# A change to a kernel

A Trainium2 kernel in raw Bass. Each change is traced through the code before it is run; then its result is given, and at the end why.

## The inputs

From the reference program:

~~~python
D_MODEL = 1024
BATCH = 1
SEQ = 256
DEPTH = 1
CHUNK = 64
N_HEADS_A = 4
HEAD_DIM_A = 64
WIDTH_A = N_HEADS_A * 2 * HEAD_DIM_A
Q_BLOCK = 128
N_HEADS_B = 8
HEAD_DIM_B = 64
WIDTH_B = N_HEADS_B * HEAD_DIM_B
N_PREV_CHUNKS = 8
REL_CLIP = 128
IN_COLS = 3 * WIDTH_A + 3 * WIDTH_B + 2 * D_MODEL
N_EXPERTS = 32
TOP_K = 4
D_FF = 1024
SWIGLU_ALPHA = 1.702
SWIGLU_LIMIT = 7.0
EXPERT_BLOCK = 128
DEEPNORM_ALPHA = (2 * DEPTH) ** 0.25
DEEPNORM_BETA = (8 * DEPTH) ** -0.25
LN_EPS = 1e-5
DEPTH_2 = 2
CONV_DIM = D_MODEL // 2
CONV_WIDTH = 3
HG_HEADS = 4
HG_DK = 128
HG_DV = (D_MODEL // 2) // HG_HEADS
HG_FDIM = HG_HEADS * HG_DK
HG_WIDTH = HG_HEADS * HG_DV
SB_HEADS = 16
SB_HEAD_DIM = D_MODEL // SB_HEADS
SB_WIDTH = SB_HEADS * SB_HEAD_DIM
D_FF_2 = 4 * D_MODEL
N_EVEN = (DEPTH_2 + 1) // 2
N_ODD = DEPTH_2 // 2
AB_IN = 3 * CONV_DIM + 2 * HG_FDIM + 2 * HG_WIDTH
AB_MIX = CONV_DIM + HG_WIDTH
EPS = 1e-6
_drawn_inputs = setup_inputs
def setup_inputs(seed=0):
    out = dict(first_inputs(seed))
    for name, value in second_inputs(seed + 1).items():
        if name != "x":
            out[name + "_2"] = value
    return out
def setup_inputs(seed=0):
    import zlib
    import numpy as np
    out = dict(_drawn_inputs(seed))
    spreads = {}
    factors = {'b_gate': 8.0,
     'lambda_q1': 24.707,
     'lambda_k1': 3.845,
     'lambda_q2': 4.682,
     'lambda_k2': 6.963,
     'subln_w': 5.234,
     'rel_bias': 8.0,
     'w_branch_b': 2.9,
     'b_router': 8.0,
     'b_exp_in': 8.0,
     'b_exp_out': 8.0,
     'norm_mix_2': 4.687,
     'norm_mlp_2': 23.16,
     'hg_norm_2': 64.0,
     'lb_logits_2': 7.597,
     'q_norm_2': 200.0,
     'k_norm_2': 200.0,
     'w_qkv_2': 8.0,
     'w_out_c_2': 8.0}
    for name, (base, spread) in spreads.items():
        noise = np.random.default_rng([zlib.crc32(name.encode()), seed]).standard_normal(out[name].shape)
        drawn = base * np.exp(spread * noise) if base else spread * noise
        out[name] = __import__('jax').numpy.asarray(drawn.astype(out[name].dtype))
    for name, factor in factors.items():
        out[name] = (out[name] * factor).astype(out[name].dtype)
    return out
~~~

## The kernel

This version passes the check below. Parts that the changes do not touch are left out, as marked.

~~~python
import math
from contextlib import ExitStack
import concourse.bass as bass
import concourse.mybir as mybir
F32 = mybir.dt.float32
F32R = mybir.dt.float32r
I32 = mybir.dt.int32
ALU = mybir.AluOpType
ACT = mybir.ActivationFunctionType
AX = mybir.AxisListType.X
ds = bass.ds
P = 128
D = 1024
S = 256
TT = S // P
KT = D // P
COLS = 512
CK = 4
RING = 4
# ... lines 20 to 35 left out
class Core:
# ... lines 37 to 43 left out
    def sem(self, name):
        return self.ctx.enter_context(self.nc.semaphore(name))
class Stream:
    def __init__(self, c, name, slots):
        self.slots = slots
        self.arrived = [c.sem(f"{name}arrived{s}") for s in range(len(slots))]
# ... lines 50 to 82 left out
def make(nc, ctx, dram):
# ... lines 84 to 96 left out
    c.psum = ctx.enter_context(nc.psum_tensor("banks", [P, 8, COLS], F32))
    c.bank = [c.psum[:, b, :] for b in range(8)]
    c.arrived = [c.sem(f"arrived{s}") for s in range(RING)]
    c.high_ready = c.sem("high_ready")
    c.low_ready = c.sem("low_ready")
# ... lines 102 to 121 left out
def load_chunk(c, sp, n, slot, src, whole=False):
    if not isinstance(n, int) or n >= RING:
        sp.wait_ge(c.used if whole else c.low_ready, n - RING + 1)
    sp.dma_start(c.raw[:, slot], src).then_inc(c.arrived[slot], 16)
def split_high(c, act, n, lap, slot):
    act.wait_ge(c.arrived[slot], lap * 16)
    if not isinstance(n, int) or n >= RING:
        act.wait_ge(c.used, n - RING + 1)
    act.activation(c.wh[:, slot], c.raw[:, slot], ACT.Copy).then_inc(c.high_ready, 1)
def split_low(c, dve, n, slot):
    dve.wait_ge(c.high_ready, n + 1)
    dve.tensor_tensor(c.wl[:, slot], c.raw[:, slot], c.wh[:, slot].bitcast(F32),
                      ALU.subtract).then_inc(c.low_ready, 1)
FOR_COLUMNS = ((0, 0), (0, 1), (1, 0), (0, 2), (1, 1), (1, 2), (0, 3), (1, 3))
FOR_ROWS = tuple((m, b) for m in range(TT) for b in range(KT // 2))
BOTH_TILES = tuple(max(FOR_COLUMNS.index((m, b)) for m in range(TT)) + 1 for b in range(KT // 2))
def split_low_half(c, dve, n, h, done):
    rows = slice(h * CK // 2, (h + 1) * CK // 2)
    dve.wait_ge(c.high_ready, n + 1)
    dve.tensor_tensor(c.wl[:, n % RING, rows], c.raw[:, n % RING, rows], c.wh[:, n % RING, rows].bitcast(F32),
                      ALU.subtract).then_inc(done, 1)
def multiply_by_tiles(c, pe, n, k0, first_banks, last_banks, xh=None, xl=None):
    xh, xl = xh or c.xth, xl or c.xtl
    for m in range(TT):
        toks = slice(m * P, m * P + P)
        for chunk, banks in ((n, first_banks), (n + 1, last_banks)):
            pe.wait_ge(c.low_ready, chunk + 1)
# ... lines 149 to 153 left out
def multiply_rows(c, pe, n, slot, k0, banks, first, last, xh=None, xl=None, long=False, turn=None,
                  ks=range(CK)):
    xh, xl = xh or c.xth, xl or c.xtl
    pe.wait_ge(c.low_ready, n + 1)
    for k in ks:
        if turn is not None and k % 2 == 0:
            pe.wait_ge(c.xl_ready, turn + (k0 + k) // 2 + 1)
# ... lines 161 to 167 left out
        mm.then_inc(c.used, 1)
def multiply_tile(c, pe, n, slot, k0, bank, m, first, done=None, last=True, turn=None):
    pe.wait_ge(c.low_ready, n + 1)
    toks = slice(m * P, m * P + P)
    for k in range(CK):
        if turn is not None and k % 2 == 0:
            pe.wait_ge(c.xl_ready, turn + FOR_ROWS.index((m, (k0 + k) // 2)) + 1)
        for j, (x, w) in enumerate(((c.xth, c.wh), (c.xth, c.wl), (c.xtl, c.wh))):
            mm = pe.matmul(bank[:, :], x[:, k0 + k, toks], w[:, slot, k], start=first and k == 0 and j == 0,
                           stop=last and k == CK - 1 and j == 2, skip_group_check=True)
    if done is not None:
# ... lines 179 to 185 stand in the diff
        if turn is not None and k % 2 == 0:
            pe.wait_ge(c.xl_ready, turn + ready[(k0 + k) // 2])
        for b in range(COLS // P):
            out = banks[b // 2][:, (b % 2) * S:(b % 2) * S + S]
            cols = slice(b * P, b * P + P)
            for j, (w, x) in enumerate(((c.wh, xh), (c.wh, xl), (c.wl, xh))):
                mm = pe.matmul(out, w[:, slot, k, cols], x[:, k0 + k, :],
                               start=first and k == 0 and j == 0 and b % 2 == 0,
                               stop=last and k == CK - 1 and j == 2, skip_group_check=True)
    mm.then_inc(c.used, 1)
def linked(c, dve, ins):
# ... lines 197 to 204 left out
def layer_norm_dve(c, dve, v, x, gain, shift):
# ... lines 206 to 214 left out
    for m in range(TT):
        last = dve.scalar_tensor_tensor(x[:, m], x[:, m], c.mv[:, m, 0:1], gain, ALU.subtract, ALU.mult)
    linked(c, dve, last)
    dve.wait_ge(c.rs_ready, v + 1)
    for m in range(TT):
        last = dve.scalar_tensor_tensor(x[:, m], x[:, m], c.rs[:, m:m + 1], shift, ALU.mult, ALU.add)
# ... lines 221 to 228 left out
def turn_columns_pe(c, pe, x, at, banks, kt=4):
    for k in range(kt):
        for m in range(TT):
            t = pe.transpose(banks[k // 2][:, (k % 2) * S + m * P:(k % 2) * S + m * P + P],
                             x[:, m, (at + k) * P:(at + k) * P + P], c.ident[:, :])
        if k % 2:
            t.then_inc(c.turned, 1)
def turn_act(c, act, v, banks, kt=KT, at=0):
    for b in range(kt // 2):
        act.wait_ge(c.turned, v + b + 1)
        act.activation(c.xth[:, at + 2 * b:at + 2 * b + 2, :], banks[b][:, :].rearrange("p (k s) -> p k s", k=2),
                       ACT.Copy).then_inc(c.xh_ready, 1)
def turn_dve(c, dve, v, banks, kt=KT, at=0):
    for b in range(kt // 2):
        dve.wait_ge(c.xh_ready, v + b + 1)
        part = slice(at + 2 * b, at + 2 * b + 2)
# ... lines 245 to 254 left out
        self.layer, self.first, self.count, self.bank = layer, first, count, bank
        self.chunks = PANEL * count
        self.W = c.chunk
# ... lines 258 to 271 left out
def mod_chunk(c, pe, part, j):
# ... lines 273 to 275 left out
    pe.wait_ge(c.arrived[n % RING], (n // RING + 1) * 16)
# ... lines 277 to 328 left out
def phase_in(c):
    nc, d = c.nc, c.dram
    W = c.chunk
    panels = 10
    after = panels * 2
    w_in = d["w_in"][0]
    c.qka = c.sb("qka", [P, 2, 4, S], ctx=c.mix)
    c.at = c.sb("at", [P, 2, 512], ctx=c.mix)
    c.lam_in = c.at[:, 0, 0:4 * DA].rearrange("p (i j n) -> p i j n", i=2, j=2)
    c.subln = c.sb("subln", [P, 128], ctx=c.mix)
    c.lam = c.sb("lam", [P, 4], ctx=c.mix)
    prod = c.at[:, 0, 256:256 + 2 * DA].rearrange("p (j n) -> p j n", j=2)
# ... lines 341 to 344 left out
    lam_step = c.sem("lam_step")
    rel_rows = nc.dram_tensor("rel_rows", [HB, 512], F32).ap()
    x_loaded = [c.sem(f"x_loaded{m}") for m in range(TT)]
    bias_loaded = c.sem("bias_loaded")
    rel_stored = c.sem("rel_stored")
    c.rel_loaded = c.sem("rel_loaded")
    pool_step = c.sem("pool_step")
    c.bias_ready = c.sem("bias_ready")
    c.small_loaded = c.sem("small_loaded")
    norm_loaded = c.sem("norm_loaded")
    gate_loaded = c.sem("gate_loaded")
# ... lines 356 to 361 stand in the diff
    outs = [c.qka[:, 0], c.qka[:, 1], c.va, c.qkb[:, 0], c.qkb[:, 1], c.vb]
    given_loaded = [c.sem(f"given_loaded{i}") for i in range(2)]
    c.given_taken = c.sem("given_taken")
    given_added = c.sem("given_added")
    selector = c.mod_cols[:, 1, 0:PANELS - 1 + GROUP]
    given_sums = [c.at[:, m] for m in range(2)]
    def given_last(p):
        return sum(GIVEN_IN[0:p + 1])
    with ExitStack() as local, nc.Block() as block:
        with ExitStack() as early:
            given_rows = [c.sb("given0", [P, CK, COLS], ctx=early)]
# ... lines 373 to 376 left out
        rel_wide = c.at[0:HB, 1, :]
# ... lines 378 to 380 left out
        in_rows = gain[0:2 * KT, 0:P]
        in_cols = c.mod_cols[:, 0, 0:2 * KT]
        @block.sync
        def _(sp):
            for j, name in enumerate(("ln_in_g", "ln_in_b")):
                sp.dma_start(gain[j * KT:j * KT + KT, 0:P], d[name].rearrange("(k p) -> k p", p=P)
                             ).then_inc(norm_loaded, 16)
            for m in range(TT):
                sp.dma_start(c.x[:, m], d["x"][0, m * P:m * P + P, :]).then_inc(x_loaded[m], 16)
            def norm_columns(j, l):
                with nc.allow_non_contiguous_dma(reason="1024 numbers, once"):
# ... lines 392 to 404 stand in the diff
                if n == RING:
                    norm_columns(0, 0)
                load_chunk(c, sp, W + n, n % RING, rows_cols(w_in, n % 2 * 512, n // 2 * COLS))
            for n in range(LOADED, after + RING):
                if n % 2 == 0 and n // 2 - 2 < panels:
                    p = n // 2 - 2
                    for i in range(given_last(p - 1), given_last(p)):
                        if i == 0:
                            sp.wait_ge(normed, TT + 1)
                        elif i == 1:
                            sp.wait_ge(c.bias_ready, 2)
# ... lines 416 to 423 left out
        def _(pool):
# ... lines 425 to 431 left out
                steps += 1
                ins.then_inc(pool_step, 1)
                pool.wait_ge(pool_step, steps)
            pool.memset(c.silu[:, :, :], 0.0).then_inc(silu_zero, 1)
            pool.memset(selector, 0.0).then_inc(silu_zero, 1)
            pool.wait_ge(silu_zero, 2)
            pool.memset(selector[:, PANELS - 1:PANELS], 1.0).then_inc(silu_zero, 1)
            pool.wait_ge(bias_loaded, 16)
            lo, hi = S - 1 - CLIP, S - 1 + CLIP
            pool.tensor_copy(rel_wide[:, 0:lo], rel_wide[:, lo:lo + 1].to_broadcast([HB, lo]))
            done(pool.tensor_copy(rel_wide[:, hi + 1:512], rel_wide[:, hi:hi + 1].to_broadcast([HB, 511 - hi])))
# ... lines 443 to 448 stand in the diff
                                                              ap=[[1, P], [1, S]])).then_inc(c.rel_loaded, 16)
            done(pool.memset(mask[:, :, :], 0.0))
            for m in range(TT):
                done(pool.memset(mask[0:CHUNK, m, m * P + CHUNK:S], NEG))
                if m < TT - 1:
                    done(pool.memset(mask[CHUNK:P, m, m * P + P:S], NEG))
            done(pool.iota(dist[:, :, :], pattern=[[P, TT], [-1, S]], base=0, channel_multiplier=1,
                           allow_small_or_imprecise_dtypes=True))
            done(pool.tensor_scalar(away[:, :, :], dist[:, :, :], -1.0, None, ALU.mult))
            for t, sign in ((dist, 1), (away, -1)):
                done(pool.affine_select(out=t[:, :, :], in_=t[:, :, :], compare_op=ALU.is_ge, fill=0.0, base=0,
# ... lines 460 to 500 left out
        def _(dve):
            for m in range(TT):
                dve.wait_ge(x_loaded[m], 16)
                for h in range(2):
                    st = dve.bn_stats(c.stats[:, m, h, :], c.x[:, m, h * 512:h * 512 + 512])
            linked(c, dve, st)
            for m in range(TT):
                agg = dve.bn_aggr(c.mv[:, m, :], c.stats[:, m].rearrange("p a b -> p (a b)"))
            linked(c, dve, agg)
            linked(c, dve, dve.tensor_scalar(c.rv[:, :], c.mv[:, :, 1], EPS_LN, None, ALU.add))
            dve.wait_ge(cols_turned, 1)
            dve.tensor_copy(in_cols[:, :], c.bank[0][:, 0:2 * KT])
            dve.reciprocal(c.rv[:, :], c.rv[:, :]).then_inc(c.rv_ready, 1)
            dve.wait_ge(c.rs_ready, 1)
# ... lines 515 to 522 stand in the diff
                part = slice(2 * b, 2 * b + 2)
                whole = shift[:, b % 2 * COLS:b % 2 * COLS + COLS].rearrange("p (k s) -> p k s", k=2)
                for k in (2 * b, 2 * b + 1):
                    x = dve.tensor_scalar(whole[:, k % 2], c.bank[4 + b][:, k % 2 * S:k % 2 * S + S],
                                          in_cols[:, k:k + 1], in_cols[:, KT + k:KT + k + 1], ALU.mult, ALU.add)
                linked(c, dve, x)
                dve.tensor_tensor(c.xtl[:, part, :], whole, c.xth[:, part, :].bitcast(F32),
                                  ALU.subtract).then_inc(c.xl_ready, 1)
            def given_chunk(i):
                m, h = i // PANEL, i % PANEL
                dve.wait_ge(given_loaded[i % 2], 16 * (i // 2 + 1))
# ... lines 534 to 549 left out
            for p in range(panels):
                for n in range(2 * p + AHEAD, min(2 * p + AHEAD + 2, after)):
                    split_low(c, dve, W + n, n % RING)
# ... lines 553 to 579 left out
                for b in range(2):
                    if kinds[p] == "T":
# ... lines 582 to 587 left out
                    else:
                        g = slice((p - 6) * COLS, (p - 5) * COLS)
                        last = dve.tensor_tensor(c.gates[:, b, g], banks[b][:, :], c.gates[:, TT - 1, g], ALU.add)
# ... lines 591 to 595 left out
        def _(pe):
            pe.wait_ge(ident_step, 2)
            pe.wait_ge(norm_loaded, 32)
            pe.transpose(c.bank[0][:, 0:2 * KT], in_rows, c.ident[0:2 * KT, 0:2 * KT]).then_inc(cols_turned, 1)
            for m in range(TT):
                pe.wait_ge(normed, m + 1)
                for k in range(KT):
                    t = pe.transpose(c.bank[4 + k // 2][:, (k % 2) * S + m * P:(k % 2) * S + m * P + P],
                                     c.x[:, m, k * P:k * P + P], c.ident[:, :])
                    if m == TT - 1 and k % 2:
                        t.then_inc(c.turned, 1)
            for p in range(panels):
                if p >= 2:
# ... lines 609 to 617 stand in the diff
                        pe.wait_ge(silu_zero, 3)
                    pe.matmul(c.bank[7][0:GROUP, :], selector[:, PANELS - 1 - m:PANELS - 1 - m + GROUP], given_sums[m % 2],
                              start=m == 0, stop=False, skip_group_check=True).then_inc(given_added, 1)
    c.chunk += after
FIRST_MOD = PANELS
ATTENDED = 2 * HA + HB
def phase_attend(c):
    nc, d = c.nc, c.dram
    units = ATTENDED
    diff = 2 * HA
    scored = c.unit_scored = c.sem("scored")
# ... lines 629 to 641 left out
    with ExitStack() as local:
# ... lines 643 to 645 left out
        at = c.at
# ... lines 647 to 654 left out
        W, after = part.W, part.chunks - GIVEN
# ... lines 656 to 665 left out
        def _(pe):
            def scores(u):
# ... lines 668 to 671 left out
                for j in range(2):
                    half = slice(j * 64, j * 64 + 64)
                    out = c.bank[2 * (u % 2) + j][:, 0:S]
                    mm = pe.matmul(out, qk[half, 0, h, m * P:m * P + P], qk[half, 1, h, :],
# ... lines 676 to 686 left out
            def mix(u):
# ... lines 688 to 691 left out
                for j in range(1 if u < diff else 2):
                    for k in range(TT):
                        wt = at[:, u % 2, (2 * j + k) * P:(2 * j + k) * P + P]
# ... lines 695 to 718 left out
            multiply_rows(c, pe, W + after, after % RING, CK, c.bank[2:4], True, True)
# ... lines 720 to 722 left out
            multiply_rows(c, pe, W + after + 1, (after + 1) % RING, CK, c.bank[4:6], True, True)
            mod_turn_pe(c, pe, part, 0)
        @block.scalar
        def _(act):
# ... lines 727 to 735 left out
            def key(u):
# ... lines 737 to 740 left out
                act.activation(at[:, u % 2, 0:w], c.bank[4 + u % 2][:, 0:w], ACT.Copy).then_inc(keyed, 1)
# ... lines 742 to 758 left out
        def _(dve):
            dve.wait_ge(c.bias_ready, 1)
            def bias(u):
# ... lines 762 to 769 left out
                dve.tensor_tensor(s[:, u % 2], c.psum[:, 2 * (u % 2):2 * (u % 2) + 2, 0:S], b, ALU.add
# ... lines 771 to 805 left out
            for u in range(units + 2):
# ... lines 807 to 810 left out
                if u == units + 1:
                    dve.sem_inc(c.low_ready, after)
                    split_low(c, dve, W + after, after % RING)
# ... lines 814 to 826 left out
            split_low(c, dve, W + after + 1, (after + 1) % RING)
# ... lines 828 to 835 left out
def phase_merge(c):
    nc, d = c.nc, c.dram
    W = c.chunk
    after = 8
    w_out = d["w_out"][0]
    st, it = c.moe_ring, c.items
# ... lines 842 to 857 left out
    with ExitStack() as local:
        mg = c.o
        gb = c.at
        norm = c.qka[:, :, :, :].rearrange("p j h s -> p j (h s)")
        bias_rows = c.at[:, 0, :]
# ... lines 863 to 865 left out
        before = c.sb("before", [P, P], ctx=local)
# ... lines 867 to 879 left out
        def _(sp):
            def expert(n):
                layer, e, which = first_chunks()[n]
                w = d["w_exp_in" if layer == 1 else "w_exp_out"][0, e]
                sp.dma_start(st.slots[n], (first_rows if layer == 1 else second_rows)(w, which)
                             ).then_inc(st.arrived[n], 16)
# ... lines 886 to 892 left out
            for j in range(2):
                sp.wait_ge(c.low_ready, W + after - RING + 2 * j + 2)
# ... lines 895 to 944 left out
        def _(dve):
# ... lines 946 to 948 left out
            for p in range(2):
                split_low(c, dve, W + 2 + p, (2 + p) % RING)
# ... lines 951 to 958 left out
            split_low(c, dve, W + 4, 4 % RING)
# ... lines 960 to 972 left out
            split_low(c, dve, W + 5, 5 % RING)
            turn_dve(c, dve, 10, c.bank[6:8], 4, 0)
            for n in range(6, after):
                split_low(c, dve, W + n, n % RING)
# ... lines 977 to 1024 left out
            for m in range(TT):
                last = dve.scalar_tensor_tensor(c.place[:, m, 0], c.bank[5][:, m * E:m * E + E], 1.0, c.pick[:, m],
# ... lines 1027 to 1032 left out
        def weights_dve(dve):
# ... lines 1034 to 1038 left out
            for m in range(TT):
                last = dve.tensor_tensor(hit[:, m], hit[:, m], gate[:, m].unsqueeze(2).to_broadcast([P, TOPK, E]),
# ... lines 1041 to 1056 left out
        def _(pe):
            turned_all(c, pe, 6, 4)
            multiply_rows(c, pe, W + 2, 2 % RING, 0, c.bank[0:2], True, True)
# ... lines 1060 to 1065 left out
            multiply_rows(c, pe, W + 4, 4 % RING, CK, c.bank[4:6], True, False, long=True)
            pe.wait_ge(merged, 4)
            turn_columns_pe(c, pe, mg, 4, c.bank[6:8])
            multiply_rows(c, pe, W + 5, 5 % RING, CK, c.bank[0:2], True, False, long=True)
# ... lines 1070 to 1118 left out
FF = 1024
# ... lines 1120 to 1127 left out
        def sem(signal):
            return c.sem("item_" + signal)
# ... lines 1130 to 1162 left out
        bank = c.bank[hid_banks(c, par) + g]
# ... lines 1164 to 1194 left out
def first_layer_pe(c, st, pe, k, slot, laps, par, own):
    pe.wait_ge(st.arrived[slot], laps)
    for r in range(2):
        for pn in range(2):
            for half in range(2):
                at = r * 2 * FF + half * FF + pn * COLS
                mm = pe.matmul(c.bank[hid_banks(c, par) + pn][half * HALF:half * HALF + HALF, :],
                               c.xs[:, 2 * k + r, own * CAP:own * CAP + CAP], st.slots[slot][:, at:at + COLS], start=k == 0 and r == 0,
                               stop=k == FIRST - 1 and r == 1, skip_group_check=True)
    mm.then_inc(st.used, 1)
def second_layer_pe(c, st, pe, j, slot, laps, par, halves=None):
    pe.wait_ge(st.arrived[slot], laps)
    for r in range(4):
        if halves is not None and r == 2:
            pe.wait_ge(halves, 16 * (E * ITEM // EXPERT_SLOTS + 1))
        for half in range(2):
            at = r * D + half * COLS
            mm = pe.matmul(c.bank[hid_banks(c, par)][half * HALF:half * HALF + HALF, :], c.acts[:, 4 * j + r, :],
                           st.slots[slot][:, at:at + COLS], start=j == 0 and r == 0, stop=j == SECONDS - 1 and r == 3,
                           skip_group_check=True)
    mm.then_inc(st.used, 1)
def turn_hidden_pe(c, pe, it, seq, par):
    pe.wait_ge(it.gate_kept, seq + 1)
    pe.wait_ge(it.up_kept, seq + 1)
    for q in range(KT):
        pn, at = q // CK, q % CK
        t = pe.transpose(c.bank[hid_banks(c, par) + pn][:, q % CK * P:q % CK * P + P],
                         c.hid[:, pn, at::CK], c.ident[:, :])
    t.then_inc(it.turned, 1)
def combine_pe(c, pe, it, seq, par, tile_done=None):
    pe.wait_ge(it.y_kept, seq + 1)
    pe.wait_ge(it.back_kept, seq + 1)
    for m in range(TT):
        if m and tile_done is not None:
            mm.then_inc(tile_done, 1)
        for half in range(2):
            rows = slice(half * HALF, half * HALF + HALF)
            mm = pe.matmul(c.bank[2 * m + half], c.back[rows, m * P:m * P + P], c.y[rows, :],
# ... lines 1233 to 1249 left out
def swiglu_dve(c, st, dve, it, seq, par, expert, free):
# ... lines 1251 to 1257 left out
    turned = c.psum[:, b0:b0 + 2, :].rearrange("p b (j x) -> p (b j) x", j=CK)
    def bias(at):
        return c.bias_in[:, ds(expert * 16 + at, 8)].unsqueeze(2).to_broadcast([P, 8, CAP])
# ... lines 1261 to 1283 left out
def first_chunks():
    turn = [(layer, 2 - layer, which) for layer, which in order_of(True)]
    return ([(1, 0, k) for k in range(FIRST)] + turn)[:EXPERT_SLOTS]
def phase_experts(c):
    nc, d = c.nc, c.dram
    W = c.chunk
    w1, w2 = d["w_exp_in"][0], d["w_exp_out"][0]
    st, it = c.moe_ring, c.items
# ... lines 1292 to 1323 left out
    c.last_half = st.arrived[(E * ITEM) % EXPERT_SLOTS]
    def load_spill(eng, name):
        c.any_spill[name] = eng.value_load(c.spill[0:1, PASSES * E:PASSES * E + 1], min_val=0, max_val=1)
    with ExitStack() as local:
# ... lines 1328 to 1331 left out
        def _(sp):
            def turn(seq, lap, u, more, later):
                for j, (layer, which) in enumerate(order_of(more, later)):
# ... lines 1335 to 1340 left out
                    if isinstance(seq, int) and seq == last and j == SECONDS - 1:
                        sp.dma_start(st.slots[slot(u, j)][:, 0:2 * D], rows[:, 0:2 * D]
                                     ).then_inc(st.arrived[slot(u, j)], 16)
# ... lines 1344 to 1346 left out
                    else:
                        sp.dma_start(st.slots[slot(u, j)], rows).then_inc(st.arrived[slot(u, j)], 16)
            for u in range(CYCLE):
                turn(u, 0, u, True, True)
            sp.wait_ge(c.routed, SPILL_KNOWN)
            load_spill(sp, "sp")
            with sp.Fori(1, E // CYCLE) as i:
                for u in range(CYCLE):
                    turn(i * CYCLE + u, i, u, True, True)
            for u in range(E % CYCLE):
                seq = E // CYCLE * CYCLE + u
                turn(seq, E // CYCLE, u, seq + 1 < E, seq + 2 < E)
        @block.scalar
        def _(act):
# ... lines 1361 to 1370 left out
            def turn(seq, lap, u, more, later):
# ... lines 1372 to 1378 left out
            turns(act, turn)
# ... lines 1380 to 1388 left out
        def _(dve):
# ... lines 1390 to 1395 left out
            def turn(seq, lap, u, more, later):
# ... lines 1397 to 1407 left out
            turns(dve, turn)
# ... lines 1409 to 1415 left out
        def _(pe):
# ... lines 1417 to 1442 left out
            def turn(seq, lap, u, more, later):
# ... lines 1444 to 1459 left out
            turns(pe, turn, 0, E // CYCLE - 1)
            residual_pe()
            turns(pe, turn, E // CYCLE - 1, E // CYCLE)
# ... lines 1463 to 1481 left out
def spill_bodies(c):
# ... lines 1483 to 1485 left out
    it = c.items
# ... lines 1487 to 1513 left out
    def spill_sp(sp):
        def body(seq, item, e):
            for j in range(ITEM):
                w = (w1 if j < FIRST else w2)[ds(e, 1)].rearrange("a r c -> (a r) c")
                sp.wait_ge(st.used, used(seq, j + 1 - SPILL_SLOTS))
                sp.dma_start(st.slots[j % SPILL_SLOTS], first_rows(w, j) if j < FIRST else second_rows(w, j - FIRST)
                             ).then_inc(st.arrived[j % SPILL_SLOTS], 16)
# ... lines 1521 to 1596 left out
def square_tile_act(c, act, m, junk, ready):
    act.wait_ge(c.x_ready, ready)
# ... lines 1599 to 1645 left out
def low(c, dve, n):
    split_low(c, dve, n, n % RING)
def make_recur(c):
# ... lines 1649 to 1651 left out
    c.spans = c.sem("spans")
    c.decays = c.sem("decays")
    c.scaled = c.sem("scaled")
    c.paired = c.sem("paired")
    c.zeroed = c.sem("zeroed")
    c.dd = [c.ht[:, 0:4, :].rearrange("p k s -> p (k s)"), c.ht[:, 4:8, :].rearrange("p k s -> p (k s)")]
    c.chunk_ones = c.dd[0]
    c.qq = [c.ab, c.ac]
    c.kk = [c.sb("kk0", [P, HG, S], ctx=cm), c.sb("kk1", [P, HG, S], ctx=cm)]
    c.key = c.sb("key", [P, HG, S], ctx=cm)
    c.lb = c.sb("lb", [P, 3, HG], ctx=cm)
# ... lines 1663 to 1668 stand in the diff
def chunks(t):
    flat = t.rearrange("p h s -> p (h s)") if len(t.shape) == 3 else t
    return flat.rearrange("p (h c s) -> p h c s", h=HG, c=CH)
def bounds_first_dve(c, dve):
    linked(c, dve, dve.tensor_tensor(c.tail[:, :], c.lb_in[:, 0], c.lb_in[:, 1], ALU.max))
    linked(c, dve, dve.tensor_tensor(c.tail[:, :], c.tail[:, :], c.lb_in[:, 2], ALU.max))
    dve.tensor_tensor(c.lb[:, :, :], c.lb_in[:, :, :], c.tail[:, :].unsqueeze(1).to_broadcast([P, 3, HG]),
                      ALU.subtract).then_inc(c.lb_step, 1)
def bounds_dve(c, dve):
    dve.wait_ge(c.lb_exp, 1)
    linked(c, dve, dve.tensor_reduce(c.tail[:, :], c.lb[:, :, :].rearrange("p r h -> p h r"), AX, ALU.add))
# ... lines 1680 to 1686 left out
def span_dve(c, dve, l):
    w, x, b = WIDTHS[l], c.dd[l % 2], c.f
# ... lines 1689 to 1708 left out
def scale_dve(c, dve, l):
    w = WIDTHS[l]
    dve.wait_ge(c.decays, l)
    if l >= 3:
        dve.wait_ge(c.paired, l - 1)
    dve.tensor_tensor(halves(c.qq[l % 2][:, :, :], w)[:, :, 1], halves(c.q[:, :, :], w)[:, :, 1],
                      halves(c.dd[l % 2], w)[:, :, 1], ALU.mult)
    dve.tensor_tensor(halves(c.kk[l % 2][:, :, :], w)[:, :, 0], halves(c.key[:, :, :], w)[:, :, 0],
                      halves(c.dd[l % 2], w)[:, :, 0], ALU.mult).then_inc(c.scaled, 1)
def phase_project_ab(c):
    nc, d = c.nc, c.dram
# ... lines 1720 to 1726 stand in the diff
    spill_sp, spill_act, spill_dve, spill_pe = spill_bodies(c)
    c.moe_summed = c.sem("moe_summed")
    lns = 3
    panels = 7
    kinds = "TTTTTNN"
    evacuated = c.sem("ab_evacuated")
    stat_step = c.sem("stat_step")
    conv_loaded = c.sem("conv_loaded")
    mask_step = c.mask_step = c.sem("mask_step")
    c.masks = 1 + 3 * 7
    sigmoid_ready = c.sem("hg_sigmoid")
# ... lines 1738 to 1740 left out
    gap_loaded = ring.arrived[EXPERT_SLOTS - 5:EXPERT_SLOTS - 5 + BEFORE // 2]
# ... lines 1742 to 1759 left out
    part.W = c.chunk + 2 * panels
# ... lines 1761 to 1766 left out
    if True:
# ... lines 1768 to 1812 left out
        def _(act):
            spill_act(act)
            ready_roots_act(c, act)
            act.activation(junk[:, 1], c.psum[:, 2:4, :].rearrange("p h n -> p (h n)"), ACT.Identity, accum_out=c.ss[:, 1:2]
                           ).then_inc(stat_step, 1)
            act.wait_ge(stat_step, 1)
            act.activation(c.mv[:, 1, 0:1], c.ss[:, 1:2], ACT.Copy, scale=-1.0 / D).then_inc(stat_step, 1)
            root_tile_act(c, act, lns, 0)
            act.wait_ge(stat_step, 2)
            act.activation(junk[:, 1], c.psum[:, 2:4, :].rearrange("p h n -> p (h n)"), ACT.Square, bias=c.mv[:, 1, 0:1],
# ... lines 1823 to 1857 left out
            act.activation(c.hg[:, :, :], c.psum[:, 0:2, :], ACT.Sigmoid).then_inc(sigmoid_ready, 1)
# ... lines 1859 to 1861 left out
        def _(dve):
# ... lines 1863 to 1865 left out
            norm_apply_dve(c, dve, lns, 0, c.psum[:, 0:2, :], c.ln2[:, 0, :], c.ln2[:, 1, :])
            dve.wait_ge(stat_step, 3)
            linked(c, dve, dve.tensor_scalar(c.rv[:, 1:2], c.mv[:, 1, 1:2], 1.0 / D, EPS_LN, ALU.mult, ALU.add))
            dve.reciprocal(c.rv[:, 1:2], c.rv[:, 1:2]).then_inc(c.rv_ready, 1)
            linked(c, dve, dve.scalar_tensor_tensor(c.x[:, 1].rearrange("p (h n) -> p h n", h=2), c.psum[:, 2:4, :],
                                                    c.mv[:, 1, 0:1], c.ln2[:, 0, :].rearrange("p (h n) -> p h n", h=2),
                                                    ALU.add, ALU.mult))
            dve.wait_ge(c.rs_ready, lns + 2)
            dve.scalar_tensor_tensor(c.x[:, 1], c.x[:, 1], c.rs[:, 1:2], c.ln2[:, 1, :], ALU.mult, ALU.add
                                     ).then_inc(c.x_ready, 1)
            rms_tile_dve(c, dve, 0, 1)
# ... lines 1877 to 1883 stand in the diff
            split_low_half(c, dve, W, 1, c.low_ready)
            halve_pairs_dve(c, dve, entry, slice(3, 6))
            low(c, dve, W + 1)
            halve_pairs_dve(c, dve, entry, slice(6, KT))
            for p in range(panels):
                for n in range(2 * p + 2, min(2 * p + 4, 2 * panels)):
                    low(c, dve, W + n)
                if p == 3:
                    bounds_first_dve(c, dve)
                if p == 4:
                    bounds_dve(c, dve)
# ... lines 1895 to 1909 left out
                for b in range(2):
# ... lines 1911 to 1915 left out
                    elif p == 2:
                        last = dve.tensor_tensor(c.ac[:, tiles, :], wide, c.ac[:, tiles, :], ALU.mult)
                    elif kinds[p] == "T":
# ... lines 1919 to 1921 left out
                    else:
                        last = dve.tensor_tensor(outs[p][:, b, :], bank, outs[p][:, b, :], ALU.mult)
                last.then_inc(evacuated, 1)
                if p == 2:
# ... lines 1926 to 1930 left out
                    for back in (1, 2):
                        for k in range(4):
                            last = dve.scalar_tensor_tensor(c.ya[:, k, back:S], c.ac[:, k, 0:S - back],
# ... lines 1934 to 1938 left out
        def _(pe):
            for j in range(BEFORE):
                pe.wait_ge(gap_loaded[j // 2], 16 * (E * ITEM // EXPERT_SLOTS + 2))
                mod_product(c, pe, part, j, gap[:, j])
            keep_busy(c, pe, c.bank[4], 9)
            spill_pe(pe)
            keep_busy(c, pe, c.bank[4], 12)
            scale_turn_tile_pe(c, pe, entry, 0, 0)
            scale_turn_tile_pe(c, pe, entry, 0, 1, 1)
            for p in range(panels):
                if p >= 2:
                    pe.wait_ge(evacuated, p - 1)
                for h in range(2):
# ... lines 1952 to 1958 stand in the diff
    c.chunk += 2 * panels
def phase_recur(c):
    nc, d = c.nc, c.dram
    W = c.chunk + PANEL * SCAN_MOD - BEFORE
    levels = len(WIDTHS)
    masked = c.sem("masked")
    summed = c.sem("summed")
    out_step = c.sem("out_step")
    yb_ready = c.sem("yb_ready")
    ya_split = c.sem("ya_split")
    block = c.block
    with ExitStack() as local:
        qq, kk, key = c.qq, c.kk, c.key
        kk0, kk1 = kk
        part = c.scan_part
        sq = c.sb("hsq", [P, TT, HG], ctx=local)
        @block.sync
        def _(sp):
            load_static(c, sp, RING, part.chunks - BEFORE + 4 + LOADED)
            sp.wait_ge(c.mod_stored, part.stored)
        @block.gpsimd
        def _(pool):
            for l in range(3, levels - 1):
                span_dve(c, pool, l)
# ... lines 1983 to 1990 stand in the diff
                high(c, act, W + n)
            act.wait_ge(summed, 2)
            act.activation(kk0[:, :, :].rearrange("p h s -> p (h s)").rearrange("p (m n) -> p m n", m=TT),
                           c.psum[:, 4:6, :], ACT.Square).then_inc(out_step, 1)
            act.wait_ge(out_step, 3)
            act.activation(sq[:, :, :], sq[:, :, :], ACT.Sqrt).then_inc(out_step, 1)
            for n in range(AHEAD, 4):
                high(c, act, W + n)
            act.wait_ge(c.hg_loaded, 16)
            for h in range(HG):
                act.wait_ge(c.turned, 24 + h // 2 + 1)
                x = act.activation(c.xth[:, 4 + h, :], c.bank[4 + h // 2][:, h % 2 * S:h % 2 * S + S], ACT.Copy,
                                   scale=c.hnorm[:, h:h + 1])
                if h % 2:
                    x.then_inc(c.xh_ready, 1)
            mod_store_act(c, act, part)
            for n in range(4, 4 + AHEAD):
                high(c, act, W + n)
            norm_act(c, act, 0, c.h, mlp_entry(c, 0))
        @block.vector
        def _(dve):
# ... lines 2012 to 2017 stand in the diff
                if l > 0:
                    dve.wait_ge(masked, l)
                dve.copy_predicated(c.h[:, 0].rearrange("p (n t) -> p n t", n=8),
                                    m.bitcast(I32).unsqueeze(1).to_broadcast([P, 8, P]),
                                    c.psum[:, 2 * (l % 2):2 * (l % 2) + 2, :].rearrange("p b (n t) -> p (b n) t", t=P)
                                    ).then_inc(masked, 1)
            dve.wait_ge(c.zeroed, 7)
            dve.wait_ge(c.mask_step, c.masks)
            for s in range(1, levels + 2):
                if s == levels - 1:
                    dve.wait_ge(c.spans, s - 1)
                    span_dve(c, dve, s)
                if 3 <= s <= levels:
# ... lines 2031 to 2037 stand in the diff
                              ).then_inc(ya_split, 1)
            mod_passed(c, dve, c.low_ready, part)
            low(c, dve, W)
            mod_sums_dve(c, dve, part)
            low(c, dve, W + 1)
            dve.wait_ge(out_step, 1)
            squares = kk0[:, :, :].rearrange("p h s -> p (h s)").rearrange("p (m h n) -> p (m h) n", m=TT, h=HG)
            linked(c, dve, dve.tensor_reduce(sq[:, :, :].rearrange("p m h -> p (m h)"), squares, AX, ALU.add))
            dve.tensor_scalar(sq[:, :, :], sq[:, :, :], 1.0 / P, EPS_RMS, ALU.mult, ALU.add).then_inc(out_step, 1)
            dve.wait_ge(out_step, 2)
            dve.reciprocal(sq[:, :, :], sq[:, :, :]).then_inc(out_step, 1)
            dve.wait_ge(out_step, 4)
            for m in range(TT):
                for h in range(HG):
                    head = slice(h * P, h * P + P)
                    last = dve.scalar_tensor_tensor(c.v[:, m, head], c.bank[4 + m][:, head], sq[:, m, h:h + 1],
# ... lines 2054 to 2072 left out
        def _(pe):
            def pairs(l):
# ... lines 2075 to 2077 left out
                if l >= 2:
                    pe.wait_ge(masked, l - 1)
# ... lines 2080 to 2084 left out
                mm.then_inc(c.paired, 1)
            def sums(l):
                pe.wait_ge(masked, l + 1)
# ... lines 2088 to 2102 left out
            multiply_rows(c, pe, W, W % RING, 0, c.bank[2:4], True, False, long=True)
            mod_fold_pe(c, pe, part)
            multiply_rows(c, pe, W + 1, (W + 1) % RING, 0, c.bank[0:2], True, False, long=True, ks=range(0, 3))
# ... lines 2106 to 2108 left out
            multiply_rows(c, pe, W + 1, (W + 1) % RING, 0, c.bank[0:2], False, False, long=True, ks=range(3, CK))
# ... lines 2110 to 2131 left out
class Entry:
    def __init__(self, turn, order, lead, banks, layer, j):
        self.turn, self.order, self.lead, self.banks = turn, order, lead, banks
        self.layer, self.j = layer, j
def scale_turn_tile_pe(c, pe, entry, ready, m, behind=None):
    pe.wait_ge(c.h_ready, ready + m + 1)
    for k in range(KT):
        if behind is not None and k % 2 == 0 and k // 2 >= behind:
            pe.wait_ge(c.xh_ready, entry.turn + entry.order.index((0, k // 2 - behind)) + 1)
# ... lines 2141 to 2144 left out
def modulate_pairs_act(c, act, entry, places):
    shift = mod_cols(c, entry.layer, 3 * entry.j)
    for m, b in entry.order[places]:
        act.wait_ge(c.turned, entry.turn + FOR_ROWS.index((m, b)) + 1)
# ... lines 2149 to 2152 left out
def halve_pairs_dve(c, dve, entry, places):
    for m, b in entry.order[places]:
        dve.wait_ge(c.xh_ready, entry.turn + entry.order.index((m, b)) + 1)
# ... lines 2156 to 2203 left out
def phase_mlp(c, layer):
    nc, d = c.nc, c.dram
    W = c.chunk
# ... lines 2207 to 2211 left out
    with ExitStack() as local:
# ... lines 2213 to 2217 left out
        def panel_banks(p):
            return c.psum[:, 4 + 2 * p:6 + 2 * p, :].rearrange("q b (k s) -> q (b k) s", k=2)
# ... lines 2220 to 2256 left out
        def _(dve):
            dve.sem_inc(c.act_ready, 2) if layer == 0 else None
            def quarter(i, more):
                def low_of(j):
                    if j < QUARTER or more:
                        split_low(c, dve, i * QUARTER + (W + j), (W + j) % RING)
# ... lines 2263 to 2288 left out
        def _(pe):
            for m in range(TT):
                scale_turn_tile_pe(c, pe, entry, TT + 2 * TT * layer, m)
            def quarter(i, first, last):
                for p in range(2):
                    pe.wait_ge(c.relu_ready, i * 2 + (done + p + 1))
                    for h in range(2):
                        j = 2 * p + h
                        multiply_cols(c, pe, i * QUARTER + (W + j), (W + j) % RING, h * CK,
                                      c.bank[4 + 2 * p:6 + 2 * p], h == 0, h == 1,
                                      turn=entry.turn if first and p == 0 else None, ready=BOTH_TILES)
                for h in range(2):
                    pe.wait_ge(c.act_ready, i * 2 + (done + h + 3))
                    for p in range(2):
                        j = 4 + 2 * h + p
                        if not (last and h == 1):
                            multiply_rows(c, pe, i * QUARTER + (W + j), (W + j) % RING, h * CK,
# ... lines 2306 to 2316 left out
def phase_qkv(c):
    nc, d = c.nc, c.dram
    W = c.chunk
# ... lines 2320 to 2327 left out
    masked = c.sem("unseen_step")
# ... lines 2329 to 2335 left out
    with ExitStack() as local:
# ... lines 2337 to 2349 left out
        def _(pool):
            pool.wait_ge(c.x_ready, SEEN + 2 * SEEN_EACH)
            pool.memset(c.ones[:, :], 1.0).then_inc(masked, 1)
            pool.wait_ge(masked, 1)
            pool.memset(c.unseen[:, :], 0.0).then_inc(masked, 1)
            pool.wait_ge(masked, 2)
            pool.affine_select(out=c.unseen[:, :], in_=c.unseen[:, :], compare_op=ALU.is_gt, fill=NEG, base=0,
                               pattern=[[-1, P]], channel_multiplier=1).then_inc(masked, 1)
            pool.wait_ge(masked, 3)
        @block.scalar
        def _(act):
            for j, name in enumerate(("q_norm_2", "k_norm_2")):
                act.dma_start(gain[:, j, :], d[name][0].partition_broadcast(P)).then_inc(gains_loaded, 16)
            for p in range(panels):
# ... lines 2364 to 2372 left out
                if p in (3, 5):
                    t = p // 2 - 1
                    for b in range(4):
                        act.wait_ge(qk_turned, 4 * t + b + 1)
                        act.activation((c.qt, c.kt)[t][:, 2 * b:2 * b + 2, :],
                                       c.bank[4 + b].rearrange("p (k s) -> p k s", k=2), ACT.Copy).then_inc(qk_kept, 1)
        @block.vector
        def _(dve):
            for p in range(panels):
# ... lines 2382 to 2392 left out
                dve.tensor_copy(out[:, :, cols], c.psum[:, p % 2 * 2:p % 2 * 2 + 2, :]).then_inc(evacuated, 1)
# ... lines 2394 to 2409 left out
        def _(pe):
            entry = qkv_entry(c)
            def first_panel(m, h):
                n = W + h
                multiply_tile(c, pe, n, n % RING, h * CK, c.bank[m], m, h == 0, c.used if m == TT - 1 else None, h == 1,
                              entry.turn)
# ... lines 2416 to 2421 left out
            for p in range(panels):
                if p >= 2:
                    pe.wait_ge(evacuated, p - 1)
                for h in range(2 if p > 0 else 0):
                    n = W + 2 * p + h
                    multiply_rows(c, pe, n, n % RING, h * CK, c.bank[p % 2 * 2:p % 2 * 2 + 2], h == 0, h == 1)
# ... lines 2428 to 2439 left out
def phase_stick(c):
# ... lines 2441 to 2443 left out
    W = c.chunk + PANEL * STICK_MOD
# ... lines 2445 to 2458 left out
    with ExitStack() as local:
# ... lines 2460 to 2463 left out
        at = c.sb("weights_t", [P, 2, 512], ctx=local)
# ... lines 2465 to 2480 left out
        def _(pe):
            def scores(u):
# ... lines 2483 to 2485 left out
                for j in range(2):
                    half = slice(j * 64, j * 64 + 64)
                    mm = pe.matmul(c.bank[2 * m + j][:, 0:w], c.qt[half, u // 2, m * P:m * P + P],
                                   c.kt[half, u // 2, 0:w], start=True, stop=True)
# ... lines 2490 to 2499 left out
            def mix(u):
# ... lines 2501 to 2503 left out
                for k in range(u % 2 + 1):
                    for j in range(2):
                        v0 = (u // 2 * 2 + j) * SD
                        mm = pe.matmul(mixture[j * SD:j * SD + SD], c.v16[:, k, v0:v0 + SD],
                                       at[:, u % 2, (2 * j + k) * P:(2 * j + k) * P + P],
# ... lines 2509 to 2540 left out
        def _(act):
            mod_bias_load(c, act, part)
            def split(u):
                z = c.psum[:, 2 * (u % 2):2 * (u % 2) + 2, 0:width(u)]
# ... lines 2545 to 2551 left out
            def key(u):
# ... lines 2553 to 2556 left out
                act.activation(at[:, u % 2].rearrange("p (j k) -> p j k", j=2)[:, :, 0:w],
                               c.bank[4 + u % 2].rearrange("p (j k) -> p j k", j=2)[:, :, 0:w], ACT.Copy
                               ).then_inc(keyed, 1)
            def keep_high(u):
                act.wait_ge(mixed, ATTENDED + u + 1)
                act.activation(place(c.xth, u), mixture, ACT.Copy).then_inc(o_high, 1)
# ... lines 2563 to 2582 left out
        def _(dve):
            dve.wait_ge(edge, 1)
            def cover(u):
                w = width(u)
                dve.wait_ge(scored, ATTENDED + u + 1)
                z = c.psum[:, 2 * (u % 2):2 * (u % 2) + 2, w - P:w]
# ... lines 2589 to 2613 left out
            mod_passed(c, dve, c.low_ready, part)
# ... lines 2615 to 2684 left out
~~~

## The check

Each version is built for the chip and then run in the instruction-level simulator with its race detector on. The run must end, and the outputs must be finite and agree with the reference within bounds. A version can fail by a data race, a semaphore race, a deadlock, NaN or inf, wrong values, a read of memory that it has not written, or a refusal by the build. The simulator fills memory that was never written with NaN and refuses most reads of bytes that still belong to an earlier tile.

## Change 1, to the kernel above

~~~diff
--- before.py
+++ after.py
@@ -179,7 +179,10 @@
         mm.then_inc(done, 1)
 def multiply_cols(c, pe, n, slot, k0, banks, first, last, xh=None, xl=None, turn=None, ready=(1, 2, 3, 4), half=None):
     xh, xl = xh or c.xth, xl or c.xtl
-    pe.wait_ge(half or c.low_ready, 1 if half else n + 1)
+    if half is None:
+        pe.wait_ge(c.low_ready, n + 1)
+    else:
+        pe.wait_ge(c.first_low, half)
     for k in range(CK):
         if half is not None and k == CK // 2:
             pe.wait_ge(c.low_ready, n + 1)
@@ -356,6 +359,7 @@
     ident_step = c.sem("ident_step")
     normed = c.sem("normed")
     cols_turned = c.sem("in_cols_turned")
+    c.first_low = c.sem("first_low")
     evacuated = c.sem("in_evacuated")
     gates_ready = c.gates_ready = c.sem("gates_ready")
     kinds = "TTNTTNNNNN"
@@ -392,13 +396,16 @@
                     sp.dma_start(c.norm_cols[:, l, j, :], d[("norm_mix_2", "norm_mlp_2")[j]][l].rearrange(
                         "(k p) -> p k", p=P)).then_inc(c.norm_loaded, 16)
             for n in range(LOADED):
-                if n == 1:
-                    sp.wait_ge(x_loaded[TT - 1], 16)
+                if n == 0:
+                    for m in range(TT):
+                        sp.wait_ge(x_loaded[m], 16)
+                if n in (1, 2):
+                    sp.wait_ge(c.arrived[n - 1], 16)
                 if n == RING:
                     sp.wait_ge(c.xl_ready, KT // 2)
                     for row, name in ((gain, "ln_in_g"), (shift, "ln_in_b")):
                         sp.dma_start(row[:, :], d[name].partition_broadcast(P)).then_inc(norm_loaded, 16)
-                if n == 2:
+                if n == RING:
                     sp.wait_ge(c.rs_ready, 1)
                     with nc.allow_non_contiguous_dma(reason="1024 numbers, once"):
                         sp.dma_start(cv[:, :], d["c_2"][0].rearrange("(k p) -> p k", p=P)).then_inc(c_loaded, 16)
@@ -443,6 +450,7 @@
             done(pool.tensor_copy(rel_back[:, 0:511], rel_wide[:, 510::-1]))
             pool.dma_start(rel_rows[:, 0:511], rel_back[:, 0:511]).then_inc(rel_stored, 16)
             pool.wait_ge(rel_stored, 16)
+            pool.wait_ge(c.arrived[RING - 1], 16)
             for h in range(HB):
                 for m in range(TT):
                     pool.dma_start(c.rel[:, h, m, :], bass.AP(tensor=rel_rows.tensor, offset=h * 512 + m * P,
@@ -515,8 +523,10 @@
             for m in range(TT):
                 dve.tensor_scalar(c.x[:, m], c.x[:, m], c.mv[:, m, 0:1], c.rs[:, m:m + 1], ALU.subtract, ALU.mult
                                   ).then_inc(normed, 1)
-            split_low(c, dve, W, 0)
+            split_low_half(c, dve, W, 0, c.first_low)
             for b in range(KT // 2):
+                if b == 1:
+                    split_low_half(c, dve, W, 1, c.low_ready)
                 if b == 2:
                     split_low(c, dve, W + 1, 1)
                 dve.wait_ge(c.xh_ready, b + 1)
@@ -609,9 +619,12 @@
                     pe.wait_ge(evacuated, p - 1)
                 for h in range(2):
                     n = 2 * p + h
-                    (multiply_cols if kinds[p] == "T" else multiply_rows)(
-                        c, pe, W + n, n % RING, h * CK, c.bank[p % 2 * 2:p % 2 * 2 + 2], h == 0, h == 1,
-                        turn=0 if p == 0 else None)
+                    if p == 0:
+                        multiply_cols(c, pe, W + n, n % RING, h * CK, c.bank[0:2], h == 0, h == 1, turn=0,
+                                      half=1 if h == 0 else None)
+                    else:
+                        (multiply_cols if kinds[p] == "T" else multiply_rows)(
+                            c, pe, W + n, n % RING, h * CK, c.bank[p % 2 * 2:p % 2 * 2 + 2], h == 0, h == 1)
                 for m in range(given_last(p - 1) // PANEL, given_last(p) // PANEL):
                     pe.wait_ge(c.given_taken, PANEL * m + PANEL)
                     if m == 0:
@@ -1663,6 +1676,7 @@
     c.lb2 = c.sb("lb2", [P, 3, HG], ctx=cm)
     c.tail = c.sb("tail", [P, HG], ctx=cm)
 WIDTHS = (0, 1, 2, 4, 8, 16, 32, 64, 128)
+BLOCK_LEVELS = (6, 7)
 def halves(t, w):
     flat = t.rearrange("p h s -> p (h s)") if len(t.shape) == 3 else t
     return flat.rearrange("p (b h w) -> p b h w", h=2, w=w)
@@ -1720,7 +1734,6 @@
     W = c.chunk
     ring = c.moe_ring
     entry = ab_entry(c)
-    first_low = c.sem("first_low")
     def panel_banks(p):
         at = 2 - p % 2 * 2
         return c.bank[at:at + 2]
@@ -1877,7 +1890,7 @@
             gain_dve(c, dve, 0, 0)
             dve.sem_inc(c.moe_summed, 2)
             diag_tile_dve(c, dve, FIRST_RMS, 0)
-            split_low_half(c, dve, W, 0, first_low)
+            split_low_half(c, dve, W, 0, c.first_low)
             rms_tile_dve(c, dve, 1, 2)
             diag_tile_dve(c, dve, FIRST_RMS + 1, 1)
             halve_pairs_dve(c, dve, entry, slice(0, 3))
@@ -1952,7 +1965,7 @@
                     n = W + 2 * p + h
                     if p == 0:
                         multiply_cols(c, pe, n, n % RING, h * CK, panel_banks(p), h == 0, h == 1, turn=entry.turn,
-                                      ready=BOTH_TILES, half=first_low if h == 0 else None)
+                                      ready=BOTH_TILES, half=2 if h == 0 else None)
                     else:
                         (multiply_cols if kinds[p] == "T" else multiply_rows)(
                             c, pe, n, n % RING, h * CK, panel_banks(p), h == 0, h == 1)
@@ -1983,8 +1996,20 @@
         @block.scalar
         def _(act):
             mod_bias_load(c, act, part)
+            def keep_blocks(l):
+                w = WIDTHS[l]
+                act.wait_ge(c.paired, l + 1)
+                act.wait_ge(masked, l)
+                for at in range(0, P, 2 * w):
+                    x = act.activation(
+                        c.h[at:at + w, 0].rearrange("p (n t) -> p n t", n=8)[:, :, at + w:at + 2 * w],
+                        c.psum[at:at + w, 2 * (l % 2):2 * (l % 2) + 2, :].rearrange("p b (n t) -> p (b n) t", t=P)[
+                            :, :, at + w:at + 2 * w], ACT.Copy)
+                x.then_inc(masked, 1)
             for l in range(3, levels):
                 decay_act(c, act, l)
+                if l - 1 in BLOCK_LEVELS:
+                    keep_blocks(l - 1)
             mod_passed(c, act, c.high_ready, part)
             act.activation(c.xth[:, 0:4, :], c.ya[:, :, :], ACT.Copy).then_inc(ya_split, 1)
             for n in range(AHEAD):
@@ -2012,6 +2037,7 @@
             def mask(l):
                 dve.wait_ge(c.paired, l + 1)
                 if l == levels - 1:
+                    dve.wait_ge(masked, l)
                     dve.tensor_copy(c.h[:, 1, 0:512], c.bank[2 * (l % 2)]).then_inc(masked, 1)
                     return
                 m = c.ident[:, :] if l == 0 else c.level_mask[:, l - 1]
@@ -2031,7 +2057,7 @@
                     scale_dve(c, dve, s - 1)
                 if s == 1:
                     mask(0)
-                if s >= 3:
+                if s >= 3 and s - 2 not in BLOCK_LEVELS:
                     mask(s - 2)
             dve.wait_ge(ya_split, 1)
             dve.tensor_tensor(c.xtl[:, 0:4, :], c.ya[:, :, :], c.xth[:, 0:4, :].bitcast(F32), ALU.subtract
~~~

### Trace

1. The diff, in order.
- `multiply_cols`: `half` becomes a count awaited on `c.first_low`.
- `phase_in`: creates `c.first_low`.
- Sync: chunk 0 waits for both `x_loaded`, chunks 1 and 2 wait for the previous arrival, and the `cv` load moves from n=2 to n=RING.
- GpSimd: waits for `c.arrived[3]` before the `c.rel` loads.
- VectorE: splits chunk 0 into halves, rows 0:2 and 2:4 of `c.wl` slot 0.
- TensorE: panel 0 calls `multiply_cols` with `half=1`, banks 0 and 1.
- `BLOCK_LEVELS = (6, 7)` is added.
- `phase_project_ab`: loses its own semaphore and awaits 2.
- `phase_recur`: ScalarE `keep_blocks` replaces VectorE `mask` at levels 6 and 7, over `c.h[:, 0]`, PSUM banks 0 to 3 and `masked`; `mask(8)` gains a wait.

2. Counts on `c.first_low`. `split_low_half(c, dve, W, 0, c.first_low)` in `phase_in` takes it to 1, and the call in `phase_project_ab` takes it to 2. The waits are `half=1` and `half=2`. A value of 2 cannot come from the first phase, which has one increment. `c.first_low` is created in `phase_in` ahead of both uses and comes from the outer `ctx` through `c.sem`. The rename reaches all three printed uses.

3. Is `low_ready` still one increment per chunk? Chunk 0 now gets its increment from half 1, at b=1; chunk 1 follows at b=2. Both are on VectorE, so the order is 1, 2, then the panel loop. The total is unchanged.

4. Does the slot agree? `split_low_half` uses `n % RING` with n=W, where the old call said slot 0. Sync's first four loads go to slots 0 to 3 and skip the reuse wait only for `n < RING`, on W+n. A nonzero W would already make them wait on earlier work, and this phase loads `x` first. W starts in `Core`, whose line is left out; the new pool wait for 16 also fits W=0. With W=0 the slot is 0.

5. Panel 0 by hand. TensorE waits `first_low` 1. At k=0 it waits `xl_ready` 1 and reads `wl` rows 0 and 1; k=1 needs nothing new. At k=2 = CK//2 it waits `low_ready` 1, then `xl_ready` 2, and reads rows 2 and 3. VectorE does half 0, b=0 (`xl_ready` 1), half 1 (`low_ready` 1), b=1 (`xl_ready` 2). VectorE never waits for the multiplication there, so no circle forms. `wh` is complete because half 0 waits `high_ready` W+1, and the increment sits on the whole-slot activation. For h=1 `half` is None, so `low_ready` 2 is awaited in full.

6. Could bank 0 be overwritten too early? `dve.tensor_copy(in_cols[:, :], c.bank[0][:, 0:2 * KT])` precedes the half split on VectorE's strict FIFO queue, so `first_low` 1 implies that the copy has finished. The later wait on `rs_ready` sits between them as well. The turned tiles are in banks 4 to 7, so `c.bank[0:2]` is clear of them.

7. Sync's new waits. Chunk 0 waits on `x_loaded`, whose DMAs Sync issued earlier. Chunk 1 waits `arrived[0]` at 16 and chunk 2 `arrived[1]` at 16. Each slot's next increment is a load issued later, so only the first DMA can meet 16; the full increment is what the Trainium skill's DMA page requires. Chunk 3 has no new wait.

8. The moved `cv` load. At n=RING Sync now first waits `xl_ready` 4, loads gain and shift, then waits `rs_ready` 1 and loads `cv`. The question is a cycle: does anything behind `xl_ready` 4 need `c_loaded`? The VectorE lines need `xh_ready`, `high_ready` and `rs_ready`. `high_ready` 2 needs chunk 1, already issued. ScalarE's body in this phase is left out, so the place of its wait on `c_loaded` cannot be read. A wait there ahead of the `xh_ready` increments would close a circle. No printed line puts one there, and `silu_zero` reaches TensorE only in the given part after a panel. This stays the unproved spot.

9. GpSimd's wait for `c.arrived[RING - 1]` at 16. Chunk 3 is issued before the n=RING block, after `x_loaded`, `arrived[0]` and `arrived[1]`, none of which needs GpSimd. Sync's later wait on `bias_ready` 2 stands in the second loop, after chunk 3. No circle. Chunk 7 into slot 3 only raises the same count past 16.

10. `keep_blocks` shapes. Level 6: w=32, at=0 and 64, partitions 0:32 and 64:96, columns 32:64 and 96:128 of each of eight 128-wide groups. Level 7: w=64, at=0, partitions 0:64, columns 64:128. Source and destination are both [w, 8, w]. ScalarE may read PSUM and write SBUF, and partitions step by one row in dim 0.

11. Is this the region that the mask named? `scale_dve` scales `q` in half 1 and `key` in half 0, so valid products pair an earlier key with a later query. Are keys on the partitions? The output in `c.bank[4 + m][:, head]` is normalised per token partition, and a matmul computes `lhsT.T @ rhs`, so the weights in `c.h` have source on partitions and target on columns. Rows `at:at+w` and columns `at+w:at+2w` are the block. The construction of `level_mask` is left out, but seven masks for levels 1 to 7 fit.

12. Order on `masked`. VectorE does mask 0 at s=1 and masks 1 to 5 at s=3 to 7, giving 6. s=8 and s=9 skip levels 6 and 7. ScalarE waits `paired` 7 and `masked` 6, and makes 7; then `paired` 8 and `masked` 7, and makes 8. VectorE at s=10 waits `paired` 9 and the new `masked` 8, and makes 9. No two increments compete for one value. `masked` 6 also orders the zeroing of `c.h`, which VectorE awaited through `zeroed`. At level 6 only the second activation increments; ScalarE's FIFO puts the first before it.

13. Banks. Level 6 reads banks 0 and 1 while `pairs(7)` writes 2 and 3. `pairs(8)` waits `masked` 7, after the level 6 read. `pairs(7)` waits `masked` 6, after mask 5 read banks 2 and 3. `mask(8)` reads bank 0 only after `masked` 8, so VectorE and ScalarE share no bank at once.

14. Deadlock across the engines. ScalarE runs decay 7, keep 6, decay 8, keep 7. Keep 6 needs `pairs(6)`, hence scale 6 at s=7 on VectorE, which needs decays 6, already done. Decay 8 needs span 8; VectorE issues it at s=8 after `spans` 7 from GpSimd, with no wait on keep 6. Scale 7 at s=8 needs decays 7, before keep 6. Scale 8 at s=9 needs decays 8 and `paired` 7. Keep 7 needs `pairs(7)`, which needs scale 7 and `masked` 6. `mask(8)` is last. The chain runs out. The removed mask waits on VectorE guarded no other printed buffer: reuse of `qq` and `kk` rests on `paired` in `scale_dve`.

15. Weighing. No fault follows from printed lines. The riskiest new access is ScalarE's write into `c.h[:, 0]` beside VectorE's masked writes; `act.wait_ge(masked, l)` closes it, and the wait in `mask(8)` puts VectorE's last increment of `masked` after ScalarE's. The main doubt is a hang through the unseen `c_loaded` wait of step 8; a slot mismatch through an unseen W is smaller. The forecast is a pass.

Verdict before the run: it passes the check (chance of passing: 84 in 100).

### Result

The version passed the check. It also gave the right result on a Trainium2 chip.

## Why change 1 passed

A near version failed with a semaphore race:

~~~text
SemaphoreRace: DVE (I-7925) increments semaphore 229:masked from 8 to 9 and is not ordered after PE (I-8159)'s wait for it >= 8, which can be met by Activation (I-7795) (incremented it to 8) and also by this update: on hardware the wait may pass after either.
~~~

From that version to this one:

~~~diff
--- before.py
+++ after.py
@@ -2038,4 +2038,5 @@
                 dve.wait_ge(c.paired, l + 1)
                 if l == levels - 1:
+                    dve.wait_ge(masked, l)
                     dve.tensor_copy(c.h[:, 1, 0:512], c.bank[2 * (l % 2)]).then_inc(masked, 1)
                     return
~~~

The riskiest point is `masked` now being incremented from two engines. In the kernel before the change, VectorE did every level in order, so its own queue ordered the increments. Now ScalarE's `keep_blocks` takes the count from 6 to 7 and then to 8, and VectorE's `mask(8)` takes it to 9.

`mask(8)` first waits for `paired` 9. Of `masked`, `pairs(8)` waits only for 7, so that proves level 6 kept, not level 7. The added `dve.wait_ge(masked, l)` with l=8 puts VectorE's increment after ScalarE's last one.

The near version lacks exactly that line. Its message names DVE's increment "from 8 to 9", not ordered after PE's wait for `>= 8`, which Activation's increment to 8 also meets. The PE wait is likely `pe.wait_ge(masked, l + 1)` in `sums` at l=7. If VectorE came first, that wait could pass before ScalarE had written the level 7 block of `c.h[:, 0]`; no chip run of the near version is shown.

The deciding rule comes from the message: a wait must not be open to being met by either of two increments that nothing orders. The code shows that the line supplies the order. The passing version gave the right result in the simulator and on the chip.

The trace in hindsight. Step 12 decided it: it counts `masked` as 6, 7, 8, 9 and names "the new `masked` 8" before VectorE's increment; step 15 names the same wait. Step 12 does not name the TensorE wait for 8 that the near message reports, though it counts the increments that meet it. Step 4 rested on W, set in a left-out line; step 8 on ScalarE's left-out body; step 11 on the left-out construction of `level_mask`. The pass settles step 8's doubt about a hang on `c_loaded`, the slot doubt of step 4 and whether step 11's blocks are the right ones.

To carry over. When some increments of a counted semaphore move to another engine, check for each wait on it that the engine making the next increment has first waited for the previous engine's last one, or that its increment is ordered after that wait itself; a wait on a different semaphore such as `paired` may prove only an earlier level.
